# A change to a kernel

A Trainium2 kernel in raw Bass for eight cores. Each change is traced through the code before it is run; then its result is given, and at the end why.

## The inputs

From the reference program:

~~~python
D_MODEL = 1024
BATCH = 16
SEQ = 2048
DEPTH = 2
CHUNK = 64
D_PLE = 256
EPS = 1e-6
A_HEADS = 8
A_HEAD_DIM = 64
A_WIDTH = A_HEADS * A_HEAD_DIM
A_LEFT_CHUNKS = 8
A_BAND = (A_LEFT_CHUNKS + 1) * CHUNK
REL_MAX = 128
B_HEADS = 4
B_NOPE = 128
B_ROPE = 64
B_VDIM = 128
B_WIDTH = B_HEADS * B_VDIM
Q_LORA = 256
KV_LORA = 128
ROPE_THETA = 10000.0
Q_BLOCK = 128
MAX_POS_OFFSET = 4096
D_MIX = A_WIDTH + B_WIDTH
IN_SIZES = (A_WIDTH, A_WIDTH, A_WIDTH, A_WIDTH, Q_LORA, KV_LORA, B_ROPE, B_WIDTH)
D_IN = 4 * A_WIDTH + Q_LORA + KV_LORA + B_ROPE + B_WIDTH
kernel_name = "hybrid_chunked_relpos_mla_trunk"
def setup_inputs(seed: int = 0) -> dict:
    key = jax.random.key(seed)
    ks = jax.random.split(key, 20)
    f32 = jnp.float32
    nrm = lambda k, shape, fan_in: jax.random.normal(k, shape, f32) * (fan_in ** -0.5)
    gain = lambda k, shape: 1.0 + 0.05 * jax.random.normal(k, shape, f32)
    x = jax.random.normal(ks[0], (BATCH, SEQ, D_MODEL), f32)
    p = jax.random.normal(ks[1], (DEPTH, BATCH, SEQ, D_PLE), f32)
    offs = jax.random.randint(ks[2], (BATCH, 1), 0, MAX_POS_OFFSET, dtype=jnp.int32)
    positions = (jnp.arange(SEQ, dtype=jnp.int32)[None, :] + offs).astype(jnp.int32)
    return {
        "x": x,
        "p": p,
        "positions": positions,
        "norm_mix": gain(ks[3], (DEPTH, D_MODEL)),
        "w_in": nrm(ks[4], (DEPTH, D_MODEL, D_IN), D_MODEL),
        "rel_bias": 0.5 * jax.random.normal(ks[5], (DEPTH, A_HEADS, 2 * REL_MAX + 1), f32),
        "g_q": gain(ks[6], (DEPTH, Q_LORA)),
        "w_uq": nrm(ks[7], (DEPTH, Q_LORA, B_HEADS * (B_NOPE + B_ROPE)), Q_LORA),
        "g_kv": gain(ks[8], (DEPTH, KV_LORA)),
        "w_ukv": nrm(ks[9], (DEPTH, KV_LORA, B_HEADS * (B_NOPE + B_VDIM)), KV_LORA),
        "w_out": nrm(ks[10], (DEPTH, D_MIX, D_MODEL), D_MIX),
        "norm_ple": gain(ks[11], (DEPTH, D_MODEL)),
        "w_pe": nrm(ks[12], (DEPTH, D_PLE, D_MODEL), D_PLE),
        "w_pg": nrm(ks[13], (DEPTH, D_MODEL, D_MODEL), D_MODEL),
        "b_pg": 0.02 * jax.random.normal(ks[14], (DEPTH, D_MODEL), f32),
        "norm_final": gain(ks[15], (D_MODEL,)),
    }
~~~

## The kernel

This version passes the check below. Parts that the changes do not touch are left out, as marked.

~~~python
import contextlib
import numpy as np
import concourse.bass as bass
import concourse.mybir as mybir
from concourse.bass_utils import run_bass_kernel_spmd
F32 = mybir.dt.float32
BF16 = mybir.dt.bfloat16
I32 = mybir.dt.int32
AF = mybir.ActivationFunctionType
ALU = mybir.AluOpType
NCORES = 8
SEQ = 2048
DM = 1024
NSL = 4
SL = 512
NG = 8
# ... lines 17 to 19 left out
TWO_PI_HI = 6.28125
TWO_PI_LO = 0.0019353071795864769
PI = float(np.pi)
T_QA, T_KA, T_VA, T_GA, T_CQ, T_CKV, T_KR, T_GB = 0, 4, 8, 12, 16, 18, 19, 20
NTILE = 24
W1_ORDER = (16, 18, 20, 22, 8, 10, 4, 6, 0, 2, 12, 14)
# ... lines 26 to 31 left out
class Counts:
# ... lines 33 to 36 left out
    def up(self, name, *key):
        self.value[name] = self.value.get(name, 0) + 1
        self.when[(name,) + key] = self.value[name]
        return self.handles.get(name), 1
    def landed(self, name, *key):
        self.value[name] = self.value.get(name, 0) + 16
        self.when[(name,) + key] = self.value[name]
        return self.handles.get(name), 16
    def same(self, name, key, other):
        self.when[(name,) + key] = self.when[(name,) + other]
    def at(self, name, *key):
        return name, self.when[(name,) + key] if self.handles else 1
class NoInstruction:
    def then_inc(self, sem, n):
        return self
class Stream:
# ... lines 53 to 57 left out
    def wait_ge(self, name, value):
        if self.h is None or self.passed.get(name, 0) >= value:
            return
        self.passed[name] = value
        if self.next_wait is not None and self.next_wait[0] != name:
            self.h.wait_ge(self.counts.handles[self.next_wait[0]], self.next_wait[1])
        self.next_wait = (name, value)
# ... lines 65 to 84 left out
    def tt(self, out, in0, in1, op):
        return self.place(lambda h: h.tensor_tensor(out=out, in0=in0, in1=in1, op=op))
    def ts(self, out, in0, s1, op0, s2=None, op1=None):
        if op1 is None:
            return self.place(lambda h: h.tensor_scalar(out=out, in0=in0, scalar1=s1, scalar2=None, op0=op0))
        return self.place(lambda h: h.tensor_scalar(out=out, in0=in0, scalar1=s1, scalar2=s2, op0=op0, op1=op1))
    def stt(self, out, in0, scalar, in1, op0, op1):
        return self.place(lambda h: h.scalar_tensor_tensor(out=out, in0=in0, scalar=scalar, in1=in1, op0=op0, op1=op1))
# ... lines 93 to 96 left out
    def fill(self, out, value):
        return self.place(lambda h: h.memset(out, value))
# ... lines 99 to 101 left out
    def dma(self, out, in_):
        return self.place(lambda h: h.dma_start(out=out, in_=in_))
# ... lines 104 to 120 left out
    for hh in range(8):
# ... lines 122 to 130 left out
class Pace:
# ... lines 132 to 195 left out
        elif s[0] in ("atail", "btail"):
# ... lines 197 to 207 left out
    def fill(self, attention, other, last=True):
        i = j = 0
        while i < len(attention) or (last and j < len(other)):
            if i < len(attention) and (j == len(other) or self.when(attention[i]) <= self.pe + self.SLACK):
                self.attend(attention[i])
                i += 1
            else:
                self.spend(*other[j])
                j += 1
        return other[j:]
# ... lines 218 to 220 left out
    after = [[] for _ in range(nu + 8)]
    last_a = max(k for k in range(nu) if units[k][0] == "a")
    for k, (kind, hh, j, last) in enumerate(units):
# ... lines 224 to 238 left out
def project_steps(l, n):
    def z(tile):
        act = 0.0 if tile == T_KR or T_KA <= tile < T_VA else 1.0 if l == 0 and T_CQ <= tile < T_CKV else 0.5
        return [(0.86, 0.0, [("z", l, n, tile, 0)]), (0.86, act, [("z", l, n, tile, 1)])]
# ... lines 243 to 289 stand in the diff
def wide_steps(l):
    if l == 0:
        order = [(g, n, c) for g, n in ((1, 0), (0, 2), (1, 1), (0, 3), (1, 2), (1, 3)) for c in range(8)]
        for n in range(4, NG, 2):
            order += [(0, n + i, c) for i in range(2) for c in range(8)] + [(1, n + i, c) for i in range(2) for c in range(8)]
    else:
        order = [(1, 0, c) for c in range(8)]
        for n in range(2, NG):
# ... lines 298 to 300 left out
    def put(i, *s):
        first = s[0][0] in ("gate", "out")
        later.setdefault((i, 0 if first else 1), []).extend(s)
    for i, (gated, n, c) in enumerate(order):
# ... lines 305 to 335 left out
        if c == 7:
# ... lines 337 to 344 left out
            if l == 1:
                put(i + 6, ("frow", l, n))
                for c2 in range(8):
                    put(i + 7 + c2, ("final", l, n, c2))
                    if n + 4 < NG and c2 % 2 == 1:
                        put(i + 10 + c2, ("hload", l, n + 4, c2 // 2))
    out = [("bload", 1, 0)] if l == 0 else []
    out += [("emb", l, 1)] + [("mload", l, 3)] + [("hload", l, 3, k) for k in range(4)]
    for i in sorted(later):
# ... lines 354 to 362 stand in the diff
            steps += s
        for n in range(1, NG):
            ta, tb = attention_steps(l, n - 1)
            one, two = project_steps(l, n)
            steps.append(("xload", l, n + 1) if n + 1 < NG else ("w2", l, 0))
            pace = Pace()
            pace.fill(tb, pace.fill(ta, one, False) + two)
# ... lines 370 to 374 left out
        for c in range(8):
            more = [("gsum", l, 0, 2 * c), ("gsum", l, 0, 2 * c + 1)] if c < 4 else []
# ... lines 377 to 396 left out
        kind = s[0]
# ... lines 398 to 400 left out
        elif kind in ("lsum", "absorb"):
            take(s, 0, ROUND_BANKS)
        elif kind in ("scores", "atail", "btail", "bmix", "lq", "ltr", "xsum"):
# ... lines 404 to 407 left out
        elif kind in ("xrow", "lrow"):
# ... lines 409 to 411 left out
        elif kind in ("out", "gate", "grow", "frow"):
# ... lines 413 to 421 left out
def build_program():
    nc = bass.Bass("TRN2", target_bir_lowering=False)
    def din(name, shape, dt):
        return nc.dram_tensor(name, shape, dt, kind="ExternalInput").ap()
    def dscr(name, shape, dt):
        return nc.dram_tensor(name, shape, dt, kind="Internal").ap()
    x_d = din("x", [2, NSL, 128, 8, SL], F32)
    p_d = din("p", [2, 2, NSL, 128, 2, SL], F32)
    pos_d = din("pos", [2, SEQ], I32)
# ... lines 431 to 433 left out
    w_uv_d = din("w_uv", [2, 128, 512], F32)
# ... lines 435 to 441 left out
    rope_d = dscr("ropes", [NG, 96, SL], F32)
# ... lines 443 to 446 left out
    BANK = banks(PLAN)
# ... lines 448 to 452 left out
    with top:
        PSA = top.enter_context(nc.psum_tensor("psa", [128, 8 * 512], F32))
        PS = [PSA[:, i * 512:(i + 1) * 512] for i in range(8)]
# ... lines 456 to 459 left out
        wuv = SB("wuv", [128, 512], BF16)
        HB = SB("hb", [128, 2 * 4096], BF16)
        QB = SB("qb", [128, 2 * 4096], BF16)
        SG = SB("sg", [128, 3 * 2048], BF16)
        KA = SB("ka", [128, 4096], BF16)
        QA = SB("qa", [128, 4096], BF16)
        VA = SB("va", [128, 2, 4, 520], BF16)
        CKT = SB("ckt", [128, 5, 1024], BF16)
        CKV = SB("ckvt", [128, 20, 130], BF16)
        ONA = SB("ona", [128, 2048], BF16)
        ONB = SB("onb", [128, 2048], BF16)
        MX = SB("mx", [128, 8, 512], BF16)
        PTB = SB("pt", [128, 4096], BF16)
        SC = SB("sc", [128, 8192], BF16)
        CS = SB("cs", [128, 2, 512], F32)
        XS = SB("xs", [128, 4096], BF16)
        RB = SB("rb", [128, 2, 512], F32)
        SQ = SB("sq", [128, 4, 512], BF16)
# ... lines 478 to 493 left out
        gfin, invf = par[:, 70:78], par[:, 78:79]
# ... lines 495 to 504 left out
        MXf = MX[:, :, :].rearrange("p a b -> p (a b)")
# ... lines 506 to 508 left out
        qav = QA[:, :].rearrange("p (c k t) -> p c k t", c=4, k=2)
        CQN = [ptv(6), ptv(7)]
        SQ2 = [ONB[:, i * 512:(i + 1) * 512] for i in range(4)]
        HBUF = [[2, 3, 0, 1, 0, 1, 0, 1], [2, 3, 0, 1, 2, 3, 0, 1]]
# ... lines 513 to 537 left out
        def absorb_src(l):
            if l == 0:
                return CKT[:, 3, :], CKT[:, 4, 0:512]
            return CS[:, 0, :].bitcast(BF16), CS[:, 1, 0:256].bitcast(BF16)
        def bc_last(ap2d, n):
            return bass.AP(ap2d.tensor, ap2d.offset, [list(ap2d.ap[0]), list(ap2d.ap[1]), [0, n]])
        def bc_col(ap1, n):
            return bass.AP(ap1.tensor, ap1.offset, [list(ap1.ap[0]), [0, n]])
        def spread_rows(i, k):
            return bass.AP(rows_d.tensor, rows_d[i * 8 + k * 4, 0:1].offset, [[0, 128], [1, SL]])
# ... lines 548 to 563 stand in the diff
        for s in PLAN:
            if s[0] in ("xrow", "lrow", "grow") and s not in (("xrow", 0, 0), ("lrow", 0, 0)):
                ROW[s] = (len(ROW) % 2, len(ROW) % 12)
        STAT = {}
        turn = 0
        for s in PLAN:
            if s[0] in ("lsum", "gstat") or s[:2] == ("fstat", 1) or (s[0] == "xsum" and s[:2] + (0,) not in STAT and
# ... lines 571 to 577 left out
        C = Counts()
        def tensor_program(h):
            pe = Stream(h, C)
            free = {}
# ... lines 582 to 651 left out
            for s in PLAN:
# ... lines 653 to 691 left out
                elif kind == "lsum":
# ... lines 693 to 695 left out
                    for j in range(4):
                        for i in range(2):
                            pe.wait_ge(*(C.at("dproj", l, n, "sq", i) if l > 0 else C.at("aproj", l, n, "sq", i)))
                            sq = SQ[:, i, :] if l > 0 else CQN[i]
# ... lines 700 to 880 left out
        def scalar_program(h):
# ... lines 882 to 892 left out
            def row_copy(s, m, bank):
# ... lines 894 to 897 left out
                ac.act(RWO[0:m, w, :], PS[bank][0:m, 0:128], AF.Copy).then_inc(*C.up("arow", *s))
                rows_sent[w] = (f"row{w}",) + s
            for s in PLAN:
# ... lines 901 to 907 stand in the diff
                    if l > 0:
                        ac.wait_ge(*C.at("dmul", l - 1, NG - 1, "last"))
                    ac.wait_ge(*C.at("dpar"))
# ... lines 911 to 919 left out
                    ac.wait_ge(*C.at(xstage_sem(0, n, c), "sq", 0, n, c))
# ... lines 921 to 965 left out
                elif kind == "ltr":
                    _, l, n = s
                    ac.wait_ge(*C.at("plat", *s))
                    ac.act(CKV[:, n % 5 * 4:n % 5 * 4 + 4, 0:128], PSB[BANK[s]][:, 0:512].rearrange("p (j d) -> p j d", d=128),
                           AF.Copy).then_inc(*C.up("aproj", l, n, "ckv"))
                elif kind == "lq" and s[3] % 2 == 0:
# ... lines 972 to 978 stand in the diff
                elif kind == "scores":
                    _, l, n, k = s
                    u, hh, j, _ = UNITS[n][k]
# ... lines 982 to 1017 left out
                        ac.wait_ge(*C.at("dwide", "final", 1, s[2] - 1, 7))
                    ac.wait_ge(*C.at("prow", *s))
                    ac.act(RB[:, 1, :], PS[BANK[s]], AF.Copy).then_inc(*C.up("arow", *s))
# ... lines 1021 to 1057 stand in the diff
                dv.wait_ge(*C.at("arope", i))
                dv.ts(neg, tab[:, 0:512], -1.0, ALU.mult).then_inc(*C.up("drope", i, "neg"))
            def gate(l, n, tile, bank, f):
                out = SG[:, (tile - T_GA) * 512:(tile - T_GA + 1) * 512]
                if tile >= T_GB:
                    a = (1 + n % 2) * 2048 + (tile - T_GB) * 512
                    out = SG[:, a:a + 512]
                    if n >= 2:
                        dv.wait_ge(*C.at("dmix", l, n - 2, 4 + tile - T_GB))
# ... lines 1067 to 1069 left out
                dv.stt(out, scf(f), 1.0, PS[bank], ALU.add, ALU.mult).then_inc(*C.up("dproj", l, n, tile))
            turn = 0
            for s in PLAN:
                kind = s[0]
                if kind == "begin":
                    dv.wait_ge(*C.at("gmem", "ident"))
                    dv.copy(ident_b[:], ident_f[:]).then_inc(*C.up("dpar", 0))
                    dv.wait_ge(*C.at("par", 0))
# ... lines 1078 to 1084 stand in the diff
                    _, l, g = s
                    if g == 0:
                        if l > 0:
                            dv.wait_ge(*C.at("dmul", l - 1, NG - 1, "last"))
                        dv.fill(EB[:, :, 0:128], 1.0).then_inc(*C.up("dbias", l, 0))
                    else:
                        dv.wait_ge(*C.at("dbias", l, 0))
                        dv.fill(EB[0:64, :, 64:128], 0.0).then_inc(*C.up("dbias", l, 1))
                        dv.wait_ge(*C.at("abias", l, 1, 3))
                        dv.fill(EB[64:128, :, 128:192], 0.0).then_inc(*C.up("dbias", l, 2))
                elif kind == "xsum":
                    _, n, half = s
                    k = STAT[s]
                    src = PS[BANK[s]][:, 0:4]
# ... lines 1099 to 1115 left out
                    dv.wait_ge(*C.at(xstage_sem(l, n, c), "use", l, n, c))
                    dv.stt(hbv(n % 2, c), xstage(l, n, c), gmix[:, l, c:c + 1], rb, ALU.mult, ALU.mult).then_inc(*C.up("dnorm", l, n, c))
                elif kind == "z":
# ... lines 1119 to 1130 left out
                    elif tile == T_KR:
                        if (l, n) != (0, 0):
                            dv.wait_ge(*C.at("dproj", *slab_before(l, n), "qr", 1, 1))
                        dv.wait_ge(*C.at("cs0", l, n))
                        dv.wait_ge(*C.at("pz", l, n, tile))
                        dv.tt(scf(5)[0:64, :], PS[bank][0:64, :], CS[0:64, 0, :], ALU.mult).then_inc(*C.up("dproj", l, n, "kr", 0))
                        dv.wait_ge(*C.at("cs1", l, n))
                        dv.tt(scf(6)[0:64, :], PS[bank][64:128, :], CS[64:128, 1, :], ALU.mult).then_inc(*C.up("dproj", l, n, tile))
                    elif T_KA <= tile < T_VA:
# ... lines 1140 to 1145 stand in the diff
                        if n == 0:
                            dv.wait_ge(*C.at("gmem", "qa", l))
                        dv.wait_ge(*C.at("pz", l, n, tile))
                        dv.copy(qav[64:128, tile, 1, :], PS[bank][64:128, :]).then_inc(*C.up("dproj", l, n, tile))
# ... lines 1150 to 1152 left out
                elif kind == "lsum":
                    k = STAT[s]
                    src = PS[BANK[s]]
# ... lines 1156 to 1158 left out
                elif kind == "lnorm":
                    _, l, n = s
                    r = ("lrow", l, n)
                    first = (l, n) == (0, 0)
# ... lines 1163 to 1172 left out
                elif kind == "krt":
                    _, l, n, h0 = s
                    dv.wait_ge(*C.at("dproj", l, n, T_KR))
                    dv.tt(CKT[h0:h0 + 64, n % 5, 512:1024], scf(5)[0:64, :], scf(6)[0:64, :], ALU.add).then_inc(
                        *C.up("dproj", l, n, "krt", h0))
                elif kind == "lq" and s[3] % 2 == 1:
                    _, l, n, hh = s
# ... lines 1180 to 1186 stand in the diff
                    _, l, n, pp = s
                    dv.wait_ge(*(C.at("dproj", l, n, "krt", 64) if pp == 0 else C.at("dproj", l, n, "qr", 0, 1)))
                    for k2 in range(2):
                        dv.wait_ge(*C.at("plat", *s, k2))
                        dv.tt(scf(5 + k2), PS[BANK[s + (k2,)]], CS[:, k2, :], ALU.mult).then_inc(*C.up("dproj", l, n, "turn", pp, k2))
                    dv.wait_ge(*C.at("dproj", l, n, "turn", pp, 1))
                    for k2 in range(2):
                        h0, a = k2 * 64, n % 2 * 4096 + 2048 + (2 * pp + k2) * 512
                        if n < 2:
                            dv.wait_ge(*C.at("gmem", "qb", l, n))
# ... lines 1197 to 1210 left out
                elif kind == "values":
# ... lines 1212 to 1214 left out
                    if u == "a" and last:
# ... lines 1216 to 1220 left out
                        dv.tt(ONA[:, :].rearrange("p (q d) -> p q d", d=512)[:, :, hh * 64:(hh + 1) * 64], ov[:, :, 0:64],
                              bc_last(r, 64), ALU.mult).then_inc(*C.up("dacc", l, n, "a", hh))
                    elif u == "b" and j in (4 * t + 1, 4 * t + 3):
                        g, o = (j - 4 * t) // 2, hh % 2
                        ov = PS[ACC_B[g]][:, 0:258].rearrange("p (q d) -> p q d", d=129)
                        r = rcp[:, 2 + hh % 2, g * 2:(g + 1) * 2]
                        a = o * 512 + g * 256
                        dv.wait_ge(*C.at("ppv", l, n, k))
                        dv.recip(r, ov[:, :, 128]).then_inc(*C.up("dacc", l, n, "rb", hh, g))
                        dv.wait_ge(*C.at("dacc", l, n, "rb", hh, g))
                        dv.tt(ONB[:, a:a + 256].rearrange("p (q d) -> p q d", d=128), ov[:, :, 0:128], bc_last(r, 128),
                              ALU.mult).then_inc(*C.up("dacc", l, n, "b", hh, g))
                elif kind == "atail":
# ... lines 1234 to 1236 left out
                    if (l, n) == (1, 0):
                        dv.wait_ge(*C.at("dnorm", l, 0, 7))
# ... lines 1239 to 1284 left out
        def pool_program(h):
            po = Stream(h, C)
            before = [None]
            def alone():
                if before[0]:
                    po.wait_ge(*before[0])
# ... lines 1291 to 1299 left out
            def input_weights(l, tiles):
                for a in tiles:
                    if l > 0:
                        b = 2 + a // 8 if a < 16 else None
                        if b:
                            po.wait_ge(*C.at("awide", "fsq", 0, b - 2, 7))
                            for k in range(4):
                                po.wait_ge(*C.at(f"st{b}_{k}", 0, b - 2, 2 * k + 1))
# ... lines 1308 to 1313 stand in the diff
                po.dma(uk, w_uk_d[l].rearrange("p h d -> p (h d)")).then_inc(*C.landed("uk", l))
                po.dma(wqr[:, :, :], w_qr_d[l]).then_inc(*C.landed("wqr", l))
            rows_used = [None, None]
            masked = 0
            for s in PLAN:
                kind = s[0]
                if kind == "begin":
                    alone()
                    po.fill(ident_f[:], 1.0).then_inc(*C.up("gmem", "i0"))
# ... lines 1323 to 1327 left out
                    po.fill(ones_b[:], 1.0).then_inc(*C.up("gmem", "ones"))
                    before[0] = C.at("gmem", "ones")
                    alone()
                    po.fill(nhalf[:], -0.5).then_inc(*C.up("gmem", "nhalf"))
                    before[0] = C.at("gmem", "nhalf")
                    alone()
                    po.fill(RWC[:, :, :], 0.0).then_inc(*C.up("gmem", "rwc"))
                    before[0] = C.at("gmem", "rwc")
# ... lines 1336 to 1342 stand in the diff
                        r = rcs[:, STAT["xsum", 0, 0], 0:4]
                        po.wait_ge(*C.at("dstat", "xsum", 0, 1))
# ... lines 1345 to 1373 stand in the diff
                        r = rcs[:, STAT[s], :]
                        po.wait_ge(*C.at("dstat", *s))
                        alone()
                        po.tt(r, r, nhalf[:, :], ALU.pow).then_inc(*C.up("gpow", "lrow", 0, 0))
                        before[0] = C.at("gpow", "lrow", 0, 0)
                    else:
                        pow_rows(("lrow", l, n), rcs[:, STAT[s], :], ("dstat",) + s)
# ... lines 1381 to 1399 left out
                elif kind == "w2":
# ... lines 1401 to 1408 left out
                    po.dma(QB[:, 0:4096], w_pg_d[l].rearrange("p c n -> p (c n)")[:, 0:4096]).then_inc(*C.landed("wpg0", l))
                    po.dma(XS[:, :], w_pg_d[l].rearrange("p c n -> p (c n)")[:, 4096:8192]).then_inc(*C.landed("wpg1", l))
                    po.wait_ge(*C.at("dmix", l, NG - 2, 7))
                    po.dma(SG[:, 2048:4096], w_pe_d[l].rearrange("p c n -> p (c n)")).then_inc(*C.landed("wpe", l))
                elif kind == "emb":
                    _, l, n = s
                    if n >= 2:
                        po.wait_ge(*C.at("pwide", "emit", l, n - 2, 7))
                    elif n == 1:
# ... lines 1418 to 1430 stand in the diff
                        input_weights(1, W1_ORDER[k:k + 1])
                    elif k == 12:
                        latent_weights(1)
                    else:
                        po.dma(wuv[:], w_uv_d[1]).then_inc(*C.landed("wuv", 1))
                elif kind == "pads":
                    po.wait_ge(*C.at("pwide", "gate", 0, NG - 1, 7))
                    for i in range(2):
                        for hh in range(4):
                            h0, a = 64 if hh % 2 == 0 else 0, i * 4096 + 2048 + hh * 512
# ... lines 1441 to 1458 left out
        def sync_program(h):
# ... lines 1460 to 1462 left out
            def load_x(l, n, c, use):
                src = x_d[n // NSL, n % NSL, :, c, :] if l == 0 else h1_d[n, :, c, :]
# ... lines 1465 to 1467 left out
            def send_row(s, m, outs):
# ... lines 1469 to 1473 left out
                sp.dma(rows_d[i * 8:i * 8 + m, :], RWO[0:m, w, :]).then_inc(*C.landed(f"row{w}", *s))
                sp.wait_ge(*C.at(f"row{w}", *s))
                for k, out in enumerate(outs):
                    sp.dma(out, spread_rows(i, k)).then_inc(*C.landed(f"in{w}_{k}", *s))
                row_turn[i] = ((w, s), len(outs))
            for s in PLAN:
# ... lines 1480 to 1487 stand in the diff
                        d = sp.dma(t.bitcast(F32), x_d[0, 0, :, c:c + 2, :].rearrange("p c t -> p (c t)"))
                        d.then_inc(*C.landed(f"x0_{k}", "sq", 0, 0, c))
# ... lines 1490 to 1516 stand in the diff
                        *C.landed("cs1", l, n))
                elif kind == "bload":
                    _, l, g = s
                    if g > 0:
                        sp.wait_ge(*C.at("abias", l, 0, 3))
                    elif l > 0:
                        sp.wait_ge(*C.at("dmix", l - 1, NG - 1, 7))
                    sp.dma(SG[:, 4096:6144].bitcast(F32), extb_d[l].rearrange("p h c -> p (h c)")[:, g * 1024:(g + 1) * 1024]).then_inc(
                        *C.landed("ext", l, g))
                elif kind == "xload":
# ... lines 1527 to 1533 stand in the diff
                            if n == 1:
                                sp.wait_ge(*C.at("pwide", "gate", 0, NG - 1, 7))
# ... lines 1536 to 1542 stand in the diff
                    C.same(xstage_sem(0, n, c), ("use", 0, n, c), ("sq", 0, n, c))
                elif kind == "xout":
                    _, l, n, c = s
                    more = xnext(l, n, c)
                    if more is not None:
                        sp.wait_ge(*C.at("dnorm", l, n, c))
                        load_x(l, n, more, "use")
# ... lines 1550 to 1564 left out
                elif kind == "mload":
                    _, l, n = s
                    b = HBUF[l][n]
                    before = [m for m in range(n) if HBUF[l][m] == b]
# ... lines 1569 to 1577 left out
                elif kind == "hload":
                    _, l, n, k = s
                    b = HBUF[l][n]
                    before = [m for m in range(n) if HBUF[l][m] == b]
# ... lines 1582 to 1589 left out
                    if l == 0:
                        src = x_d[n // NSL, n % NSL, :, 2 * k:2 * k + 2, :]
                    else:
                        sp.wait_ge(*C.at(f"st{HBUF[0][n]}_{k}", 0, n, 2 * k + 1))
                        src = h1_d[n, :, 2 * k:2 * k + 2, :]
# ... lines 1595 to 1617 left out
        C.value = {}
# ... lines 1619 to 1637 left out
def _host_inputs(x, p, positions, norm_mix, w_in, rel_bias, g_q, w_uq, g_kv, w_ukv, w_out,
# ... lines 1639 to 1658 left out
    qi, ki = np.arange(128)[None, :], np.arange(128)[:, None]
    idx = np.stack([np.clip(qi - ki + 128 * d, -128, 128) + 128 for d in range(2)], axis=1)
    extb = c_(rb[:, :, idx].transpose(0, 2, 1, 3, 4).reshape(2, 128, 8, 256))
    invf = np.tile((np.float32(10000.0) ** (-np.arange(0, 64, 2, dtype=np.float32) / np.float32(64)))
# ... lines 1663 to 1686 left out
    return np.concatenate(outs, axis=0)
~~~

## The check

Each version is built for the chip and then run in the instruction-level simulator with its race detector on. The run must end, and the outputs must be finite and agree with the reference within bounds. A version can fail by a data race, a semaphore race, a deadlock, NaN or inf, wrong values, a read of memory that it has not written, or a refusal by the build. The simulator fills memory that was never written with NaN and refuses most reads of bytes that still belong to an earlier tile.

## Change 1, to the kernel above

~~~diff
--- before.py
+++ after.py
@@ -243,47 +243,49 @@
     absorb = [(0.25, 0.0, [("absorb", l, kc)]) for kc in range(2)]
     one = absorb + [(0.0, 0.0, [("tables", l, 0)])] if l > 0 and n == 0 else []
     one += z(T_CQ) + z(T_CQ + 1) + z(T_CKV) + z(T_GB)
-    one += [(0.3, 0.0, [("lsum", l, n)])] + z(T_GB + 1) + [(0.15, 0.2, [("lrow", l, n)])]
-    if l == 0 and n == 0:
-        one += [(0.0, 0.0, [("rope", 1), ("w0", 0), ("bload", 0, 0)])]
+    one += [(0.3, 0.0, [("lsum", l, n)])] + z(T_GB + 1) + [(0.15, 0.2, [("lrow", l, n)] + ([("fills",)] if l == 0 and n == 0 else []))]
     one += z(T_GB + 2) + z(T_GB + 3)
-    if l == 0 and n == 0:
-        one += absorb + [(0.0, 1.0, [("sin", 1)])]
-    one += z(T_KR)
+    start = l == 0 and n == 0
+    one += absorb if start else z(T_KR)
     lq = [[(0.43, 0.5 * (1 - hh % 2), [("lq", l, n, hh)])] for hh in range(4)]
     lr = [[(0.86, 0.0, [("lr", l, n, pp)])] for pp in range(2)]
     free = lambda *s: [(0.0, 0.0, list(s))]
-    two = [(1.73, 0.5, [("z", l, n, T_VA + j, 2)]) for j in range(4)]
-    two[1:1] = free(("krt", l, n, 0))
-    two[3:3] = free(("krt", l, n, 64))
-    two[4:4] = free(("lnorm", l, n))
+    krt = [free(("krt", l, n, 64 * i)) for i in range(2)]
+    va = [[(1.73, 0.5, [("z", l, n, T_VA + j, 2)])] for j in range(4)]
     k, q, g = ([z(a + c) for c in range(4)] for a in (T_KA, T_QA, T_GA))
-    two += k[0] + [(0.3, 0.5, [("ltr", l, n)])] + k[1] + lq[0] + lq[1] + k[2] + lq[2] + lq[3] + k[3] + lr[0] + q[0] + q[1] + lr[1]
-    if n < NG - 1:
-        two += free(("tables", l, n + 1))
-    if n == 0 and l == 0:
-        two += [(0.0, 1.5, [("bias", 0, 0), ("bload", 0, 1)])]
-    two += q[2] + q[3] + g[0] + g[1] + g[2] + g[3]
-    if n == 0 and l == 0:
-        two.append((0.0, 1.5, [("bias", 0, 1)]))
+    ltr = [(0.3, 0.5, [("ltr", l, n)])]
+    norm, tables = free(("lnorm", l, n)), free(("tables", l, n + 1)) if n < NG - 1 else []
+    if start:
+        two = va[0] + va[1] + norm + va[2] + va[3] + k[0] + ltr + k[1] + lq[0] + lq[1] + k[2] + lq[2] + lq[3] + z(T_KR) + krt[0] + krt[1]
+        two += k[3] + lr[0] + q[0] + q[1] + lr[1] + q[2] + q[3] + g[0] + g[1] + g[2] + g[3]
+    else:
+        two = va[0] + krt[0] + va[1] + krt[1] + norm + va[2] + va[3]
+        two += k[0] + ltr + k[1] + lq[0] + lq[1] + k[2] + lq[2] + lq[3] + k[3] + lr[0] + q[0] + q[1] + lr[1] + tables + q[2] + q[3]
+        two += g[0] + g[1] + g[2] + g[3]
     steps, cut = one + two, len(one)
     if n + 1 < NG:
         end = len(steps)
-        put = {end - 26 + c if c < 4 else end - 14 + c: (0.0, 0.0, ("xout", l, n + 1, c)) for c in range(8)}
-        first = end - 56 if n > 0 else end - 52
+        if start:
+            squares, sums, row, out = (end - 35, end - 26), (end - 30, end - 21), end - 18, (end - 13, end - 9)
+        else:
+            squares, sums, row, out = (end - 56, end - 46), (end - 50, end - 40), end - 36, (end - 26, end - 10)
+        put = {out[c // 4] + c % 4: (0.0, 0.0, ("xout", l, n + 1, c)) for c in range(8)}
         if l == 0:
-            more = {first + 6: ("xsum", n + 1, 1), first + 16: ("xsum", n + 1, 0), first + 17: ("xpow", l, n + 1),
-                    first + 20: ("xrow", l, n + 1)}
+            more = {sums[0]: ("xsum", n + 1, 1), sums[1]: ("xsum", n + 1, 0), sums[1] + 1: ("xpow", l, n + 1), row: ("xrow", l, n + 1)}
             for c in range(4):
-                more[first + c] = ("xsq", n + 1, 4 + c)
-                more[first + 10 + c] = ("xsq", n + 1, c)
+                more[squares[0] + c] = ("xsq", n + 1, 4 + c)
+                more[squares[1] + c] = ("xsq", n + 1, c)
         else:
             more = {end - 46: ("xpow", l, n + 1), end - 43: ("xrow", l, n + 1)}
-        if l == 0 and n == 0:
-            more[first + 5] = ("w0", 1)
-            more[first + 15] = ("w0", 2)
         for i, s in more.items():
             put[i] = (0.4 if s[0] == "xsum" else 0.1, 0.5 if s[0] == "xsq" else 0.2, s)
+        if start:
+            for k in range(12):
+                steps[k + 1][2].append(("rope", 0, k) if k < 11 else ("sin", 0))
+                steps[end - 32 + k][2].append(("rope", 1, k) if k < 11 else ("sin", 1))
+            steps[end - 19][2].append(("bload", 0, 0))
+            steps[end - 8][2].extend([("bias", 0, 0), ("bload", 0, 1)])
+            steps[end - 1][2].extend([("bias", 0, 1), ("ropeout", 0), ("tables", 0, 1), ("ropeout", 1)])
         for i, (pe, act, s) in put.items():
             steps[i] = (steps[i][0] + pe, steps[i][1] + act, steps[i][2] + [s])
     return steps[:cut], steps[cut:]
@@ -354,9 +356,8 @@
         out += later[i]
     return out
 def plan():
-    steps = [("begin",), ("rope", 0), ("xsq", 0, 0), ("xsq", 0, 1), ("xsq", 0, 2), ("xsq", 0, 3), ("xsum", 0, 0)]
-    steps += [("xsq", 0, 4), ("xsq", 0, 5), ("xsq", 0, 6), ("xsq", 0, 7), ("xsum", 0, 1), ("xpow", 0, 0), ("xrow", 0, 0)]
-    steps += [("xout", 0, 0, c) for c in range(8)] + [("xload", 0, 1), ("sin", 0), ("tables", 0, 0)]
+    steps = [("begin",)] + [("xsq", 0, c) for c in range(4)] + [("xsum", 0, 0)] + [("xsq", 0, c) for c in range(4, 8)]
+    steps += [("xsum", 0, 1), ("xpow", 0, 0), ("xrow", 0, 0)] + [("xout", 0, 0, c) for c in range(8)] + [("w0",)]
     for l in range(2):
         one, two = project_steps(l, 0)
         for _, _, s in one + two:
@@ -548,16 +549,20 @@
         def xstage(l, n, c):
             if l == 0 and n == 0 and c >= 4:
                 return HB[:, 4096 + (c - 4) * 1024:4096 + (c - 3) * 1024].bitcast(F32)
+            if l == 0 and n == 1 and c < 4:
+                return (ONA[:, c * 1024:(c + 1) * 1024] if c < 2 else CKT[:, c - 1, :]).bitcast(F32)
             if l == 1 and n == 0:
                 return MXf[:, 1024 + c % 3 * 1024:2048 + c % 3 * 1024].bitcast(F32)
             return xsf(c % 4)
         def xstage_sem(l, n, c):
             if l == 0 and n == 0:
                 return f"x0_{c // 2}"
+            if l == 0 and n == 1:
+                return f"x1_{c}"
             return f"xm{c % 3}" if l == 1 and n == 0 else f"xs{c % 4}"
         def xnext(l, n, c):
             if l == 0:
-                return c + 4 if n > 0 and c < 4 else None
+                return c + 4 if n > 1 and c < 4 else None
             k = 3 if n == 0 else 4
             return c + k if c + k < 8 else None
         ROW = {}
@@ -901,7 +906,7 @@
                 kind = s[0]
                 if kind == "sin":
                     tab = ONB[:, :] if s[1] == 0 else QB[:, 4096:6144]
-                    ac.wait_ge(*C.at("drope", s[1], "ang"))
+                    ac.wait_ge(*C.at("drope", s[1], 10))
                     ac.act(tab.bitcast(F32), MXf[:, 1024:3072].bitcast(F32), AF.Sin).then_inc(*C.up("arope", s[1]))
                 elif kind == "bias":
                     _, l, g = s
@@ -972,7 +977,7 @@
                     _, l, n, hh = s
                     if (l, n) == (0, 1):
                         for k in range(4):
-                            ac.wait_ge(*C.at(f"rope{k}", 1, 2))
+                            ac.wait_ge(*C.at(f"rope1_{k}", 2))
                     ac.wait_ge(*C.at("plat", *s))
                     a = n % 2 * 4096 + hh * 512
                     ac.act(QB[:, a:a + 512], PS[BANK[s]], AF.Copy).then_inc(*C.up("aproj", l, n, "qb", hh))
@@ -1021,37 +1026,35 @@
         def vector_program(h):
             dv = Stream(h, C)
             rows_landed = {}
-            def rope_tables(i):
+            def rope_angle(i, k):
                 pos = (MXf[:, 0:1024] if i == 0 else PTB[:, 1024:2048]).bitcast(I32)
                 ang = MXf[:, 1024:3072].bitcast(F32)
                 ki, kf = PTB[:, 0:1024].bitcast(I32), PTB[:, 0:1024].bitcast(F32)
                 a0, a1 = ang[:, 0:512], ang[:, 512:1024]
-                if i == 0:
-                    dv.wait_ge(*C.at("dpar"))
+                if k > 0:
+                    dv.wait_ge(*C.at("drope", i, k - 1))
+                if k == 0:
+                    dv.wait_ge(*(C.at("dpar") if i == 0 else C.at("arope", 0)))
+                    dv.wait_ge(*C.at(f"pos{i}", i))
+                    dv.ts(a0, pos, invf[:, 0:1], ALU.mult).then_inc(*C.up("drope", i, k))
+                elif k == 1:
+                    dv.ts(ki, a0, float(1 / (2 * np.pi)), ALU.mult).then_inc(*C.up("drope", i, k))
+                elif k == 2:
+                    dv.stt(a0, ki, -TWO_PI_HI, a0, ALU.mult, ALU.add).then_inc(*C.up("drope", i, k))
+                elif k == 3:
+                    dv.stt(a0, ki, -TWO_PI_LO, a0, ALU.mult, ALU.add).then_inc(*C.up("drope", i, k))
+                elif k == 4:
+                    dv.ts(kf, a0, PI, ALU.is_gt, -2 * PI, ALU.mult).then_inc(*C.up("drope", i, k))
+                elif k == 6:
+                    dv.ts(kf, a0, -PI, ALU.is_lt, 2 * PI, ALU.mult).then_inc(*C.up("drope", i, k))
+                elif k == 8:
+                    dv.ts(a1, a0, PI / 2, ALU.add).then_inc(*C.up("drope", i, k))
+                elif k == 9:
+                    dv.ts(kf, a1, PI, ALU.is_gt, -2 * PI, ALU.mult).then_inc(*C.up("drope", i, k))
+                elif k == 10:
+                    dv.tt(a1, a1, kf, ALU.add).then_inc(*C.up("drope", i, k))
                 else:
-                    dv.wait_ge(*C.at("arope", 0))
-                dv.wait_ge(*C.at(f"pos{i}", i))
-                dv.ts(a0, pos, invf[:, 0:1], ALU.mult).then_inc(*C.up("drope", i, 0))
-                dv.wait_ge(*C.at("drope", i, 0))
-                dv.ts(ki, a0, float(1 / (2 * np.pi)), ALU.mult).then_inc(*C.up("drope", i, 1))
-                dv.wait_ge(*C.at("drope", i, 1))
-                dv.stt(a0, ki, -TWO_PI_HI, a0, ALU.mult, ALU.add).then_inc(*C.up("drope", i, 2))
-                dv.wait_ge(*C.at("drope", i, 2))
-                dv.stt(a0, ki, -TWO_PI_LO, a0, ALU.mult, ALU.add).then_inc(*C.up("drope", i, 3))
-                dv.wait_ge(*C.at("drope", i, 3))
-                dv.ts(kf, a0, PI, ALU.is_gt, -2 * PI, ALU.mult).then_inc(*C.up("drope", i, 4))
-                dv.wait_ge(*C.at("drope", i, 4))
-                dv.tt(a0, a0, kf, ALU.add).then_inc(*C.up("drope", i, 5))
-                dv.wait_ge(*C.at("drope", i, 5))
-                dv.ts(kf, a0, -PI, ALU.is_lt, 2 * PI, ALU.mult).then_inc(*C.up("drope", i, 6))
-                dv.wait_ge(*C.at("drope", i, 6))
-                dv.tt(a0, a0, kf, ALU.add).then_inc(*C.up("drope", i, 7))
-                dv.wait_ge(*C.at("drope", i, 7))
-                dv.ts(a1, a0, PI / 2, ALU.add).then_inc(*C.up("drope", i, 8))
-                dv.wait_ge(*C.at("drope", i, 8))
-                dv.ts(kf, a1, PI, ALU.is_gt, -2 * PI, ALU.mult).then_inc(*C.up("drope", i, 9))
-                dv.wait_ge(*C.at("drope", i, 9))
-                dv.tt(a1, a1, kf, ALU.add).then_inc(*C.up("drope", i, "ang"))
+                    dv.tt(a0, a0, kf, ALU.add).then_inc(*C.up("drope", i, k))
             def rope_neg(i):
                 neg = (MXf[:, 3072:4096] if i == 0 else KA[:, 2048:3072]).bitcast(F32)
                 tab = (ONB[:, :] if i == 0 else QB[:, 4096:6144]).bitcast(F32)
@@ -1078,7 +1081,7 @@
                     dv.ts(hbpg, hbpg, 0.5, ALU.mult).then_inc(*C.up("dpar", 1))
                     dv.ts(cneg, cneg, -1.0, ALU.mult).then_inc(*C.up("dpar"))
                 elif kind == "rope":
-                    rope_tables(s[1])
+                    rope_angle(s[1], s[2])
                 elif kind == "sin":
                     rope_neg(s[1])
                 elif kind == "bias":
@@ -1140,6 +1143,9 @@
                         a = n % 2 * 2048 + (tile - T_KA) * 512
                         if n == 0:
                             dv.wait_ge(*C.at("gmem", "qa", l))
+                        if (l, n) == (0, 1):
+                            for k in range(4):
+                                dv.wait_ge(*C.at(f"rope1_{k}", 2))
                         dv.wait_ge(*C.at("pz", l, n, tile))
                         dv.copy(KA[:, a:a + 512], PS[bank]).then_inc(*C.up("dproj", l, n, tile))
                     elif tile < T_KA:
@@ -1180,7 +1186,7 @@
                     a = n % 2 * 4096 + hh * 512
                     if (l, n) == (0, 1):
                         for k in range(4):
-                            dv.wait_ge(*C.at(f"rope{k}", 1, 2))
+                            dv.wait_ge(*C.at(f"rope1_{k}", 2))
                     dv.wait_ge(*C.at("plat", *s))
                     dv.copy(QB[:, a:a + 512], PS[BANK[s]]).then_inc(*C.up("dproj", l, n, "qb", hh))
                 elif kind == "lr":
@@ -1308,6 +1314,9 @@
                         else:
                             po.wait_ge(*C.at("pwide", "out", 0, 1, 7))
                     po.dma(W1[:, a:a + 2, :], w_in_d[l, :, a:a + 2, :]).then_inc(*C.landed("w1_%d" % (a // 2), l))
+            def second_slab(c):
+                po.dma(xstage(0, 1, c), x_d[0, 1, :, c, :]).then_inc(*C.landed(xstage_sem(0, 1, c), "sq", 0, 1, c))
+                C.same(xstage_sem(0, 1, c), ("use", 0, 1, c), ("sq", 0, 1, c))
             def latent_weights(l):
                 uq, uk = absorb_src(l)
                 po.dma(uq, w_qn_d[l].rearrange("p h d -> p (h d)")).then_inc(*C.landed("uq", l))
@@ -1336,7 +1345,16 @@
                     po.wait_ge(*C.at("x0_1", "sq", 0, 0, 2))
                     input_weights(0, W1_ORDER[:4])
                     latent_weights(0)
-                    input_weights(0, W1_ORDER[4:6])
+                    input_weights(0, W1_ORDER[4:8])
+                elif kind == "w0":
+                    for c in range(4, 8):
+                        po.wait_ge(*C.at("dnorm", 0, 0, c - 4))
+                        second_slab(c)
+                    input_weights(0, W1_ORDER[8:10])
+                    for c in range(4):
+                        second_slab(c)
+                    input_weights(0, W1_ORDER[10:12])
+                    po.dma(wuv[:], w_uv_d[0]).then_inc(*C.landed("wuv", 0))
                 elif kind == "xpow":
                     _, l, n = s
                     if (l, n) == (0, 0):
@@ -1345,29 +1363,30 @@
                         alone()
                         po.tt(r, r, nhalf[:, 0:4], ALU.pow).then_inc(*C.up("gpow", "xrow", 0, 0))
                         before[0] = C.at("gpow", "xrow", 0, 0)
-                        alone()
-                        po.fill(qav[64:128, :, 0, :], 0.0).then_inc(*C.up("gmem", "qa0", 0))
-                        before[0] = C.at("gmem", "qa0", 0)
-                        alone()
-                        po.fill(qav[0:64, :, 1, :], 0.0).then_inc(*C.up("gmem", "qa", 0))
-                        before[0] = C.at("gmem", "qa", 0)
-                        for i in range(2):
-                            for hh in range(4):
-                                h0, a = 64 if hh % 2 == 0 else 0, i * 4096 + 2048 + hh * 512
-                                alone()
-                                po.fill(QB[h0:h0 + 64, a:a + 512], 0.0).then_inc(*C.up("gmem", "qb", 0, i))
-                                before[0] = C.at("gmem", "qb", 0, i)
-                        for i in range(2):
-                            alone()
-                            po.fill(VA[:, i, :, :], 1.0).then_inc(*C.up("gmem", "va", 0))
-                            before[0] = C.at("gmem", "va", 0)
-                        alone()
-                        po.fill(CKV[:, :, 128:130], 1.0).then_inc(*C.up("gmem", "ckv"))
-                        before[0] = C.at("gmem", "ckv")
                     elif l == 0:
                         pow_rows(("xrow", l, n), rcs[:, STAT["xsum", n, 0], 0:4], ("dstat", "xsum", n, 0))
                     else:
                         pow_rows(("xrow", l, n), rs1[:, n, :], ("dstat", "fstat", 0, n))
+                elif kind == "fills":
+                    for i in range(2):
+                        alone()
+                        po.fill(VA[:, i, :, :], 1.0).then_inc(*C.up("gmem", "va", 0))
+                        before[0] = C.at("gmem", "va", 0)
+                    alone()
+                    po.fill(qav[64:128, :, 0, :], 0.0).then_inc(*C.up("gmem", "qa0", 0))
+                    before[0] = C.at("gmem", "qa0", 0)
+                    alone()
+                    po.fill(qav[0:64, :, 1, :], 0.0).then_inc(*C.up("gmem", "qa", 0))
+                    before[0] = C.at("gmem", "qa", 0)
+                    for i in range(2):
+                        for hh in range(4):
+                            h0, a = 64 if hh % 2 == 0 else 0, i * 4096 + 2048 + hh * 512
+                            alone()
+                            po.fill(QB[h0:h0 + 64, a:a + 512], 0.0).then_inc(*C.up("gmem", "qb", 0, i))
+                            before[0] = C.at("gmem", "qb", 0, i)
+                    alone()
+                    po.fill(CKV[:, :, 128:130], 1.0).then_inc(*C.up("gmem", "ckv"))
+                    before[0] = C.at("gmem", "ckv")
                 elif kind == "lsum":
                     _, l, n = s
                     if (l, n) == (0, 0):
@@ -1418,13 +1437,6 @@
                         for c in range(2):
                             po.wait_ge(*C.at(f"mx{c}", l, NG - 1))
                     po.dma(ptin(n % 2), p_d[l, n // NSL, n % NSL]).then_inc(*C.landed(f"pt{n % 2}", l, n))
-                elif kind == "w0":
-                    k = s[1]
-                    if k > 0:
-                        po.wait_ge(*C.at("xs3", "sq", 0, 1, 7 if k == 1 else 3))
-                    input_weights(0, W1_ORDER[6 + 2 * k:8 + 2 * k])
-                    if k == 2:
-                        po.dma(wuv[:], w_uv_d[0]).then_inc(*C.landed("wuv", 0))
                 elif kind == "w1":
                     k = s[1]
                     if k < 12:
@@ -1480,8 +1492,6 @@
                 kind = s[0]
                 if kind == "begin":
                     sp.dma(par[:], par_d).then_inc(*C.landed("par", 0))
-                    sp.dma(MXf[:, 0:1024].bitcast(I32),
-                           bass.AP(pos_d.tensor, pos_d[0, 0:1].offset, [[SL, 4], [0, 32], [1, SL]])).then_inc(*C.landed("pos0", 0))
                     for k in range(4):
                         c = 2 * k
                         t = XS[:, c * 1024:(c + 2) * 1024] if k < 2 else HB[:, 4096 + (c - 4) * 1024:4096 + (c - 2) * 1024]
@@ -1490,27 +1500,33 @@
                         C.same(f"x0_{k}", ("sq", 0, 0, c + 1), ("sq", 0, 0, c))
                         for c in (2 * k, 2 * k + 1):
                             C.same(f"x0_{k}", ("use", 0, 0, c), ("sq", 0, 0, 2 * k))
+                    sp.dma(MXf[:, 0:1024].bitcast(I32),
+                           bass.AP(pos_d.tensor, pos_d[0, 0:1].offset, [[SL, 4], [0, 32], [1, SL]])).then_inc(*C.landed("pos0", 0))
                     sp.dma(PTB[:, 1024:2048].bitcast(I32),
                            bass.AP(pos_d.tensor, pos_d[1, 0:1].offset, [[SL, 4], [0, 32], [1, SL]])).then_inc(*C.landed("pos1", 1))
-                elif kind == "sin":
+                elif kind == "sin" and s[1] == 0:
+                    sp.wait_ge(*C.at("drope", 0, "neg"))
+                    tab, neg = ONB[0:32, :].bitcast(F32), MXf[0:32, 3072:4096].bitcast(F32)
+                    for q in range(4):
+                        sp.dma(CS[q * 32:(q + 1) * 32, 0, :], tab[:, 512:1024]).then_inc(*C.landed("cs0", 0, 0))
+                    for q in range(4):
+                        sp.dma(CS[q * 32:(q + 1) * 32, 1, :], neg if q % 2 == 0 else tab[:, 0:512]).then_inc(*C.landed("cs1", 0, 0))
+                elif kind == "ropeout":
                     i = s[1]
                     tab = (ONB[:, :] if i == 0 else QB[:, 4096:6144]).bitcast(F32)
                     neg = (MXf[:, 3072:4096] if i == 0 else KA[:, 2048:3072]).bitcast(F32)
-                    if i > 0:
-                        for k in range(4):
-                            sp.wait_ge(*C.at(f"rope{k}", 0, 2))
                     sp.wait_ge(*C.at("drope", i, "neg"))
                     for k in range(4):
                         p = slice(k * 32, (k + 1) * 32)
                         for r, src in ((0, tab[p, 512:1024]), (1, neg[p, :]), (2, tab[p, 0:512])):
-                            sp.dma(rope_d[i * 4 + k, r * 32:(r + 1) * 32, :], src).then_inc(*C.landed(f"rope{k}", i, r))
+                            sp.dma(rope_d[i * 4 + k, r * 32:(r + 1) * 32, :], src).then_inc(*C.landed(f"rope{i}_{k}", r))
                 elif kind == "tables":
                     _, l, n = s
                     if n > 0:
                         sp.wait_ge(*C.at("dproj", l, n - 1, "turn", 1, 1))
                     elif l > 0:
                         sp.wait_ge(*C.at("plat", "absorb", 1, 1))
-                    sp.wait_ge(*C.at(f"rope{n % 4}", n // 4, 2))
+                    sp.wait_ge(*C.at(f"rope{n // 4}_{n % 4}", 2))
                     sp.dma(CS[:, 0, :], bass.AP(rope_d.tensor, rope_d[n, 0:1, 0:1].offset, [[0, 4], [SL, 32], [1, SL]])).then_inc(
                         *C.landed("cs0", l, n))
                     sp.dma(CS[:, 1, :], bass.AP(rope_d.tensor, rope_d[n, 32:33, 0:1].offset, [[0, 2], [SL, 64], [1, SL]])).then_inc(
@@ -1527,7 +1543,7 @@
                     _, l, n = s
                     if l == 0:
                         for c in range(4, 8):
-                            sp.wait_ge(*C.at("dnorm", 0, n - 1, c if n > 1 else c - 4))
+                            sp.wait_ge(*C.at("dnorm", 0, n - 1, c))
                             load_x(0, n, c, "sq")
                     else:
                         for c in range(3 if n == 0 else 4):
@@ -1536,7 +1552,7 @@
                             elif n > 1:
                                 sp.wait_ge(*C.at("dnorm", 1, n - 1, c + 4))
                             load_x(1, n, c, "use")
-                elif kind == "xsq" and s[1] > 0 and s[2] >= 4:
+                elif kind == "xsq" and s[1] > 1 and s[2] >= 4:
                     n, c = s[1], s[2] - 4
                     sp.wait_ge(*C.at("asq", n, 1, c))
                     load_x(0, n, c, "sq")
~~~

### Trace

1. The diff, hunk by hunk.
 - `project_steps`: for (0,0), reorders steps and spreads `rope`, `sin`, `bias`, `bload`, new `fills` and `ropeout` over step indices.
 - `plan`: drops `rope 0`, `xload 0 1`, `sin 0`, `tables 0 0`; adds `("w0",)`.
 - `xstage`, `xstage_sem`, `xnext`: slab 1 of layer 0 stages in ONA, CKT[1], CKT[2] and XS, on `x1_0..7`.
 - Scalar: `drope 10` replaces `ang`; `lq` waits `rope1_k`.
 - Vector: rope split in eleven; KA copy at (0,1) and `lq` wait `rope1_k`.
 - Pool: `second_slab`, `w0`, `fills`; the old `w0` goes.
 - Sync: `sin 0` writes CS directly; `ropeout` writes `rope_d` on `rope{i}_{k}`; `tables`, `xload`, `xsq` conditions change.

2. Step indices at (0,0). `one`: four z pairs 0-7, `lsum` 8, GB+1 at 9-10, `lrow`/`fills` 11, then 12-15, `absorb` 16-17. `two`: va 18, 19, `lnorm` 20, va 21-22, k0 23-24, `ltr` 25, k1 26-27, lq 28-29, k2 30-31, lq 32-33, T_KR 34-35, krt 36-37, k3 38-39, lr0 40, q0/q1 41-44, lr1 45, q2/q3 46-49, g 50-57. `end` is 58. Squares are 23-26 and 32-35, sums 28 and 37, `xpow` 38, `xrow` 40, `xout` 45-52. Is any index list shared? `one = absorb + ... if l > 0 and n == 0 else []` parses to `[]` here, so `absorb` enters once. Closed.

3. The rope chain. `rope 0 k` sits at 1-11 and `sin 0` at 12; `rope 1 k` at 26-36 and `sin 1` at 37. Each k above 0 waits `C.at("drope", i, k - 1)`; values 5 and 7 take the `else`, as in the old text. `rope 1 0` overwrites MXf[1024:2048] and first waits `arope 0`, the end of the Sin that read it. The Sin waits `drope i 10`, the last angle write. Closed.

4. CS at (0,0). Are the rows the same as through `rope_d`? The old load gave cos rows four times, then rows 32-95 (neg, sin) twice. The new one writes `tab[:, 512:1024]` four times, and `neg if q % 2 == 0 else tab[:, 0:512]`. The source is partitions 0:32, slab 0. `cs0` reaches 4*16 = 64, and `when` holds the last count, so T_KR at 34 waits for all four. `tables 0 1` adds to `cs0` only after `turn 1 1`, which follows T_KR on VectorE. No semaphore race.

5. Slab 1 staging. `second_slab(c)` for c 4..7 overwrites XS chunk c-4 after `dnorm 0 0 c-4`; c 0..3 go to ONA and CKT[1], CKT[2], which the printed lines leave idle then (absorb sources are CKT[3], CKT[4]). All eight chunks keep separate places, so `xnext` returning None for n = 1 loses no data. Both keys exist: `landed` "sq", `same` "use". `xload 0 2` waits `dnorm 0 1 c` for c 4..7, the reader of XS chunk c%4. ONA and CKT[1] are next written by slab 0 attention and slab 1 latents, after VectorE's own `dnorm 0 1`. Closed.

6. Pool order. `begin`, `xpow`, `w0`, `lsum`, `fills`. `w0` waits only for `dnorm 0 0 0..3`, whose row comes from the earlier `xpow`; no cycle. `fills` keeps the `gmem` keys and the `alone` chain. The QB fills cover 2048:4096 and 6144:8192, clear of the table at 4096:6144. Closed. `fills`, `ropeout` and one-element `w0` need no bank in the printed branches; the remaining branches are left out.

7. Sync order. `sin 0`, `bload 0 0` (39), `bload 0 1` (50, waits `abias 0 0 3`), then at 57 `ropeout 0`, `tables 0 1`, `ropeout 1`. `tables 0 1` reads rope_d[1] after `rope0_1`. Nothing waits on something later in sync's list, so no deadlock shows. SG[4096:6144] is reused by the gate of slab 1 only after VectorE's `abias 0 1 3` wait in `bias`.

8. Buffers `ropeout 1` reads: QB[4096:6144] and KA[2048:3072]. The `lq` writers on both engines wait all four `rope1_k` at 48, and the KA copy has the new loop. Ordered.

9. Buffers `ropeout 0` reads: ONB (table) and MXf[3072:4096] (neg), by twelve DMAs on `rope0_0..3`, issued only at step 57. Who waits for them before those bytes are rewritten? Before the change, `rope{k}` was one semaphore for both tables: `C.at(f"rope{k}", 1, 2)` was 96, so the `lq` wait of slab 1 also covered the i = 0 stores, and sync waited `rope{k} 0 2` besides. Both waits that count these stores are gone: `rope1_k` at 48 counts only the second table.

10. Remaining waits on `rope0`: `sp.wait_ge(*C.at(f"rope{n // 4}_{n % 4}", 2))`. Layer 0 no longer has `tables 0 0`, so `rope0_0` is first waited by `tables 1 0`. `rope0_1` is waited by `tables 0 1`, and reaches VectorE through `cs0`; `rope0_2` and `rope0_3` by `tables 0 2` and `tables 0 3`. An unprinted wait is ruled out, since unchanged lines could not name `rope0_k`.

11. The writer. During slab 1 VectorE runs slab 0's values: `dv.tt(ONB[:, a:a + 256]...)`, with a = 0, 256, 512, 768, on all 128 partitions. Its waits are `ppv` and `dacc`. Store `rope0_0` with r = 2 reads `tab[p, 0:512]`, which is ONB[0:32, 0:1024] in bf16 columns. The same bytes are read by the DMA and written by VectorE, and no semaphore chain joins them. Whether the same holds for the mixing writes into MX over `neg` rests on lines that are mostly left out.

12. Could the later `rope1_k` counts order the earlier stores? The Trainium skill's DMA page says completion is not FIFO per issuing engine and that two DMAs on one queue are not ordered, the completion semaphore being the order an author has. It also says each engine's increment is a strongly ordered write that lands after that engine's earlier writes; both stores have 32 rows, so all 16 engines take part and on silicon the later full count probably implies the earlier ones. That is a property of shape, not a wait on these DMAs. Whether the detector credits it is not shown. Elsewhere the kernel waits on every store by name, all four `rope1_k` included.

13. Weighing. Staging, CS, fills and ordering close. The fault left is the unguarded read of ONB by `ropeout 0` against VectorE's writes in slab 1. It exists in the wait graph on every schedule, though the distance in time makes wrong values unlikely. The forecast is a data race on ONB, tempered by step 12.

Verdict before the run: it fails with a data race (chance of passing: 40 in 100).

### Result

The version failed with a data race.

~~~text
RaceCondition: Single-core race (core 0)
WRITE(sb_onb) without proper synchronization with prior op READ(sb_onb) that updates s_rope0_0 to 48, but this WRITE only waited on s_rope0_0 >= 0. The prior op is SDMA packets on HWDGE queue of SP (qSPDynamicHW) engines 0,1,2,3,4,5,6,7,8,9,10,11,12,13,14,15 (#21 on engine 0).
Prior Instruction I-21516 :  SP DMACopy out=[dt.float32@ropes_set+32768:[[512, 32], [1, 512]]] in=[dt.float32@sb_onb_set:[[1024, 32], [1, 512]]] queue=qSPDynamicHW mode=Copy oob_is_err=True cce_op=AluOpType.bypass single_packet=False ant_dge_precooked=True  update:S[s_rope0_0]+=16
Current Instruction I-17589 : DVE TensorTensor wait:S[s_dacc]>=3 out=[dt.bfloat16@sb_onb_set:[[2048, 128], [1, 256]]] in=[dt.float32@psa_set+2048:[[4096, 128], [129, 2], [1, 128]], dt.float32@sb_rcp_set+8:[[16, 128], [1, 2], [0, 128]]] op=AluOpType.mult  update:S[s_dacc]++1
~~~

## Trying a fix

Steps 9 to 11 found it. I-21516 is `ropeout 0`'s k = 0, r = 2 store, taking `s_rope0_0` to 3 * 16 = 48; I-17589 is the `ONB` product, which waits only `s_dacc` >= 3. VectorE must wait for all four `rope0_k` before slab 0's first `ONB` write.

~~~diff
--- before.py
+++ after.py
@@ -1229,4 +1229,7 @@
                     elif u == "b" and j in (4 * t + 1, 4 * t + 3):
                         g, o = (j - 4 * t) // 2, hh % 2
+                        if (l, n) == (0, 0):
+                            for i in range(4):
+                                dv.wait_ge(*C.at(f"rope0_{i}", 2))
                         ov = PS[ACC_B[g]][:, 0:258].rearrange("p (q d) -> p q d", d=129)
                         r = rcp[:, 2 + hh % 2, g * 2:(g + 1) * 2]
~~~

Each wait asks for 48, the final count of its semaphore, so all twelve stores have read `ONB` and `neg` before the product. The `MX` tiles that cover `neg` likely come from transposed `ONB`, hence later. Sync issues `ropeout 0` before slab 0's attention and it waits only for `drope 0 neg`, so no cycle shows. The loop name `i` leaves the unit index `k` intact. The main risk is a left-out writer of `MX` or `ONB` that runs earlier. Chance of passing: 83 in 100.

The patched version passed the check.

The run confirms that the four `rope0_i` waits close the reported race and add no deadlock; the patched version was not run on a chip. It cures the fault: the `ONB` product on all 128 partitions now follows all four table blocks' reads. Given up is the overlap of those stores with slab 0's first b-head normalisation. That the `MX` writes over `neg` come later stays a guess at left-out lines; no run tested that part alone.

## Why change 1 failed

A DMA's source may be rewritten once a wait on its full completion count is ordered before the writer; the Trainium skill's DMA page makes that semaphore the author's ordering. Before the change, sync's `C.at(f"rope{k}", 0, 2)` waits in `sin 1` stood ahead of its later loads, so VectorE likely inherited them. The change deletes those waits and issues the stores at the end of slab 0's steps, and no wait for `rope0_0` is ordered before the `ONB` product. On a chip the outcome is unclear: where the `rope1_k` waits fall relative to this write rests on left-out lines.

The trace in hindsight. The forecast was right, and steps 9 to 11 decided it.

Recounted and holding: `end` = 58, the 96 of the old `rope{k}`, the 64 of `cs0`, the 48 of each `rope0_k`, and a = 0, 256, 512, 768.

The result does not settle step 12's doubt about the detector: VectorE may have met no `rope1_k` wait before this write, in which case there was no later count to credit. Step 12's "on silicon the later full count probably implies the earlier ones" stays open for the same reason. Step 11's `MX` part rests on left-out lines; if those writes are VectorE's and come later, the patched version's waits cover them as well.

To carry over. When a change moves a DMA store later, splits its completion semaphore or removes a wait for it, list each buffer the store reads. Then find a wait for that store's full count before the buffer's next writer, on the writer's engine or in a chain of waits that reaches it. A wait for the sibling semaphore counts other stores.
